# Earlier prefetch and reordered hand-offs around the mixer tail, the output projection, early routing and the start of the expert phase

A Trainium2 kernel in raw Bass, reviewed for correctness before it was run.

## The reference

~~~python
import math
import jax, jax.numpy as jnp
from jax import lax
import numpy as np
D_MODEL = 1024
BATCH = 1
SEQ = 2048
DEPTH = 1
N_MIXERS = 2
N_SSM_LAYERS = (DEPTH + N_MIXERS - 1) // N_MIXERS
N_ATTN_LAYERS = DEPTH // N_MIXERS
SSM_EXPAND = 2
SSM_D_INNER = SSM_EXPAND * D_MODEL
SSM_HEAD_DIM = 64
SSM_HEADS = SSM_D_INNER // SSM_HEAD_DIM
SSM_STATE = 128
SSM_GROUPS = 8
SSM_HEADS_PER_GROUP = SSM_HEADS // SSM_GROUPS
SSM_CONV = 4
SSM_CHUNK = 256
SSM_CONV_DIM = SSM_D_INNER + 2 * SSM_GROUPS * SSM_STATE
SSM_IN_DIM = SSM_D_INNER + SSM_CONV_DIM + SSM_HEADS
ATTN_HEADS = 16
ATTN_HEAD_DIM = D_MODEL // ATTN_HEADS
MOBA_BLOCK = 256
MOBA_TOPK = 3
Q_BLOCK = 128
N_EXPERTS = 32
N_EXPERT_GROUPS = 4
EXPERTS_PER_GROUP = N_EXPERTS // N_EXPERT_GROUPS
TOP_K = 2
D_EXPERT = 512
DEEPNORM_ALPHA = (2.0 * DEPTH) ** 0.25
DEEPNORM_BETA = (8.0 * DEPTH) ** -0.25
LN_EPS = 1e-5
RMS_EPS = 1e-5
NEG_INF = -1e30
kernel_name = "hybrid_ssd_moba_grouped_moe_deepnorm"
def layer_norm(x, g, b):
    xf = x.astype(jnp.float32)
    mu = jnp.mean(xf, -1, keepdims=True)
    var = jnp.mean(jnp.square(xf - mu), -1, keepdims=True)
    return ((xf - mu) * lax.rsqrt(var + LN_EPS) * g + b).astype(x.dtype)
def pad_seq(h, m):
    L = h.shape[1]
    Lp = -(-L // m) * m
    return jnp.pad(h, ((0, 0), (0, Lp - L), (0, 0)))
def causal_depthwise_conv(u, w, bias):
    K = w.shape[0]
    out = lax.conv_general_dilated(u, w[:, None, :], window_strides=(1,), padding=[(K - 1, 0)],
                                   dimension_numbers=('NWC', 'WIO', 'NWC'),
                                   feature_group_count=u.shape[-1])
    return out + bias
def ssd_chunked_scan(xs, dt, a, bm, cm):
    b, Lp, G, R, P = xs.shape
    N = bm.shape[-1]
    nc = Lp // SSM_CHUNK
    def chunks(t):
        return jnp.moveaxis(t.reshape(b, nc, SSM_CHUNK, *t.shape[2:]), 1, 0)
    causal = jnp.tril(jnp.ones((SSM_CHUNK, SSM_CHUNK), dtype=bool))
    def step(state, inp):
        x_c, dt_c, b_c, c_c = inp
        acum = jnp.cumsum(dt_c * a, axis=1)
        seg = acum[:, :, None] - acum[:, None, :]
        decay = jnp.exp(jnp.where(causal[None, :, :, None, None], seg, -jnp.inf))
        w = jnp.einsum('btgn,bsgn->btsg', c_c, b_c)[..., None] * decay * dt_c[:, None]
        y = jnp.einsum('btsgr,bsgrp->btgrp', w, x_c)
        y = y + jnp.einsum('btgn,bgrpn->btgrp', c_c, state) * jnp.exp(acum)[..., None]
        to_end = jnp.exp(acum[:, -1:] - acum) * dt_c
        state = (state * jnp.exp(acum[:, -1])[..., None, None]
                 + jnp.einsum('bsgn,bsgr,bsgrp->bgrpn', b_c, to_end, x_c))
        return state, y
    state0 = jnp.zeros((b, G, R, P, N), jnp.float32)
    _, ys = lax.scan(step, state0, (chunks(xs), chunks(dt), chunks(bm), chunks(cm)))
    return jnp.moveaxis(ys, 0, 1).reshape(b, Lp, G, R, P)
def gated_group_rmsnorm(y, z, w):
    g = y * jax.nn.silu(z.astype(jnp.float32))
    gs = g.reshape(*g.shape[:-1], SSM_GROUPS, -1)
    gs = gs * lax.rsqrt(jnp.mean(gs * gs, -1, keepdims=True) + RMS_EPS)
    return gs.reshape(g.shape) * w
def mamba2_mixer(h, w_in, conv_w, conv_b, dt_bias, a_log, d_skip, norm_w, w_out):
    b, L, _ = h.shape
    hp = pad_seq(h, SSM_CHUNK)
    Lp = hp.shape[1]
    zxbcdt = hp @ w_in
    z, xbc, dt = jnp.split(zxbcdt, [SSM_D_INNER, SSM_D_INNER + SSM_CONV_DIM], axis=-1)
    xbc = jax.nn.silu(causal_depthwise_conv(xbc, conv_w, conv_b)).astype(jnp.float32)
    xs, bm, cm = jnp.split(xbc, [SSM_D_INNER, SSM_D_INNER + SSM_GROUPS * SSM_STATE], axis=-1)
    xs = xs.reshape(b, Lp, SSM_GROUPS, SSM_HEADS_PER_GROUP, SSM_HEAD_DIM)
    bm = bm.reshape(b, Lp, SSM_GROUPS, SSM_STATE)
    cm = cm.reshape(b, Lp, SSM_GROUPS, SSM_STATE)
    dt = jax.nn.softplus(dt.astype(jnp.float32) + dt_bias.astype(jnp.float32))
    dt = dt.reshape(b, Lp, SSM_GROUPS, SSM_HEADS_PER_GROUP)
    a = -jnp.exp(a_log.astype(jnp.float32)).reshape(SSM_GROUPS, SSM_HEADS_PER_GROUP)
    y = ssd_chunked_scan(xs, dt, a, bm, cm)
    y = y + d_skip.astype(jnp.float32).reshape(SSM_GROUPS, SSM_HEADS_PER_GROUP, 1) * xs
    y = gated_group_rmsnorm(y.reshape(b, Lp, SSM_D_INNER), z, norm_w.astype(jnp.float32))
    return (y.astype(h.dtype) @ w_out)[:, :L]
def moba_mixer(h, w_qkv, w_o):
    b, L, _ = h.shape
    hp = pad_seq(h, MOBA_BLOCK)
    Lp = hp.shape[1]
    nb = Lp // MOBA_BLOCK
    nqc = Lp // Q_BLOCK
    topk = min(MOBA_TOPK, nb)
    scale = ATTN_HEAD_DIM ** -0.5
    q, k, v = jnp.split(hp @ w_qkv, 3, axis=-1)
    def heads(t):
        return t.reshape(b, Lp, ATTN_HEADS, ATTN_HEAD_DIM).transpose(0, 2, 1, 3)
    q, k, v = heads(q), heads(k), heads(v)
    kb = k.reshape(b, ATTN_HEADS, nb, MOBA_BLOCK, ATTN_HEAD_DIM)
    vb = v.reshape(b, ATTN_HEADS, nb, MOBA_BLOCK, ATTN_HEAD_DIM)
    kmean = jnp.mean(kb.astype(jnp.float32), axis=3)
    qc = q.reshape(b, ATTN_HEADS, nqc, Q_BLOCK, ATTN_HEAD_DIM).transpose(0, 2, 1, 3, 4)
    def per_batch(args):
        q_b, kb_b, vb_b, km_b = args
        def per_chunk(cargs):
            q_c, ci = cargs
            q_pos = ci * Q_BLOCK + jnp.arange(Q_BLOCK)
            own = (ci * Q_BLOCK) // MOBA_BLOCK
            gate = jnp.einsum('hqd,hnd->hqn', q_c.astype(jnp.float32), km_b)
            past = jnp.arange(nb) < own
            gate = jnp.where(past[None, None, :], gate, NEG_INF)
            _, sel = lax.top_k(gate, topk)
            sel_valid = sel < own
            k_sel = jax.vmap(lambda kh, ih: kh[ih])(kb_b, sel)
            v_sel = jax.vmap(lambda vh, ih: vh[ih])(vb_b, sel)
            s_sel = jnp.einsum('hqd,hqksd->hqks', q_c, k_sel).astype(jnp.float32) * scale
            s_sel = jnp.where(sel_valid[..., None], s_sel, NEG_INF)
            s_sel = s_sel.reshape(ATTN_HEADS, Q_BLOCK, topk * MOBA_BLOCK)
            k_own = lax.dynamic_index_in_dim(kb_b, own, axis=1, keepdims=False)
            v_own = lax.dynamic_index_in_dim(vb_b, own, axis=1, keepdims=False)
            s_own = jnp.einsum('hqd,hsd->hqs', q_c, k_own).astype(jnp.float32) * scale
            k_pos = own * MOBA_BLOCK + jnp.arange(MOBA_BLOCK)
            s_own = jnp.where(k_pos[None, None, :] <= q_pos[None, :, None], s_own, NEG_INF)
            p = jax.nn.softmax(jnp.concatenate([s_sel, s_own], axis=-1), axis=-1)
            p_sel = p[..., :topk * MOBA_BLOCK].reshape(ATTN_HEADS, Q_BLOCK, topk, MOBA_BLOCK)
            p_own = p[..., topk * MOBA_BLOCK:]
            o = (jnp.einsum('hqks,hqksd->hqd', p_sel, v_sel.astype(jnp.float32))
                 + jnp.einsum('hqs,hsd->hqd', p_own, v_own.astype(jnp.float32)))
            return o.astype(h.dtype)
        return lax.map(per_chunk, (q_b, jnp.arange(nqc)))
    o = lax.map(per_batch, (qc, kb, vb, kmean))
    o = o.transpose(0, 1, 3, 2, 4).reshape(b, Lp, D_MODEL)
    return o[:, :L] @ w_o
def grouped_moe(h, w_router, b_router, w_gate, w_up, w_down):
    b, L, D = h.shape
    t = h.reshape(-1, D)
    T = t.shape[0]
    logits = (t @ w_router).astype(jnp.float32) + b_router.astype(jnp.float32)
    probs = jax.nn.softmax(logits, axis=-1)
    pg = probs.reshape(T, N_EXPERT_GROUPS, EXPERTS_PER_GROUP)
    group_score = jnp.sum(lax.top_k(pg, TOP_K)[0], axis=-1)
    g_sel = jnp.argmax(group_score, axis=-1)
    in_group = jnp.take_along_axis(pg, g_sel[:, None, None], axis=1)[:, 0]
    top_p, top_local = lax.top_k(in_group, TOP_K)
    expert_idx = g_sel[:, None] * EXPERTS_PER_GROUP + top_local
    gates = top_p / jnp.sum(top_p, axis=-1, keepdims=True)
    flat_e = expert_idx.reshape(-1)
    order = jnp.argsort(flat_e)
    tok = order // TOP_K
    xs = t[tok]
    sizes = jnp.bincount(flat_e, length=N_EXPERTS).astype(jnp.int32)
    hg = lax.ragged_dot(xs, w_gate, sizes)
    hu = lax.ragged_dot(xs, w_up, sizes)
    ye = lax.ragged_dot(jax.nn.silu(hg) * hu, w_down, sizes)
    ye = ye * gates.reshape(-1)[order][:, None].astype(ye.dtype)
    y = jax.ops.segment_sum(ye, tok, num_segments=T)
    return y.reshape(b, L, D)
def setup_inputs(seed: int = 0) -> dict:
    key = jax.random.key(seed)
    ks = jax.random.split(key, 24)
    f32 = jnp.float32
    D = D_MODEL
    nrm = lambda k, s: jax.random.normal(k, s, f32)
    x = nrm(ks[0], (BATCH, SEQ, D))
    c = nrm(ks[1], (BATCH, D))
    w_ada = nrm(ks[2], (DEPTH, D, 6 * D)) * (0.1 * D ** -0.5)
    b_ada = nrm(ks[3], (DEPTH, 6 * D)) * 0.02
    ln_g = 1.0 + 0.02 * nrm(ks[4], (DEPTH, 2, D))
    ln_b = 0.02 * nrm(ks[5], (DEPTH, 2, D))
    ssm_w_in = nrm(ks[6], (N_SSM_LAYERS, D, SSM_IN_DIM)) * D ** -0.5
    ssm_conv_w = nrm(ks[7], (N_SSM_LAYERS, SSM_CONV, SSM_CONV_DIM)) * SSM_CONV ** -0.5
    ssm_conv_b = 0.02 * nrm(ks[8], (N_SSM_LAYERS, SSM_CONV_DIM))
    dt0 = jnp.exp(jax.random.uniform(ks[9], (N_SSM_LAYERS, SSM_HEADS), f32)
                  * (math.log(0.1) - math.log(0.001)) + math.log(0.001))
    ssm_dt_bias = dt0 + jnp.log(-jnp.expm1(-dt0))
    ssm_a_log = jnp.log(jax.random.uniform(ks[10], (N_SSM_LAYERS, SSM_HEADS), f32, 1.0, 16.0))
    ssm_d = 1.0 + 0.1 * nrm(ks[11], (N_SSM_LAYERS, SSM_HEADS))
    ssm_norm_w = 1.0 + 0.02 * nrm(ks[12], (N_SSM_LAYERS, SSM_D_INNER))
    ssm_w_out = nrm(ks[13], (N_SSM_LAYERS, SSM_D_INNER, D)) * (SSM_D_INNER ** -0.5 * DEEPNORM_BETA)
    qkv_scale = jnp.concatenate([jnp.ones((2 * D,), f32), jnp.full((D,), DEEPNORM_BETA, f32)])
    attn_w_qkv = nrm(ks[14], (N_ATTN_LAYERS, D, 3 * D)) * D ** -0.5 * qkv_scale
    attn_w_o = nrm(ks[15], (N_ATTN_LAYERS, D, D)) * (D ** -0.5 * DEEPNORM_BETA)
    w_router = nrm(ks[16], (D, N_EXPERTS)) * D ** -0.5
    b_router = 0.01 * nrm(ks[17], (N_EXPERTS,))
    moe_w_gate = nrm(ks[18], (DEPTH, N_EXPERTS, D, D_EXPERT)) * D ** -0.5
    moe_w_up = nrm(ks[19], (DEPTH, N_EXPERTS, D, D_EXPERT)) * D ** -0.5
    moe_w_down = nrm(ks[20], (DEPTH, N_EXPERTS, D_EXPERT, D)) * (D_EXPERT ** -0.5 * DEEPNORM_BETA)
    return {"x": x, "c": c, "w_ada": w_ada, "b_ada": b_ada, "ln_g": ln_g, "ln_b": ln_b,
            "ssm_w_in": ssm_w_in, "ssm_conv_w": ssm_conv_w, "ssm_conv_b": ssm_conv_b,
            "ssm_dt_bias": ssm_dt_bias, "ssm_a_log": ssm_a_log, "ssm_d": ssm_d,
            "ssm_norm_w": ssm_norm_w, "ssm_w_out": ssm_w_out,
            "attn_w_qkv": attn_w_qkv, "attn_w_o": attn_w_o,
            "w_router": w_router, "b_router": b_router,
            "moe_w_gate": moe_w_gate, "moe_w_up": moe_w_up, "moe_w_down": moe_w_down}
def reference(x, c, w_ada, b_ada, ln_g, ln_b, ssm_w_in, ssm_conv_w, ssm_conv_b, ssm_dt_bias,
              ssm_a_log, ssm_d, ssm_norm_w, ssm_w_out, attn_w_qkv, attn_w_o, w_router, b_router,
              moe_w_gate, moe_w_up, moe_w_down):
    cs = jax.nn.silu(c)
    for i in range(DEPTH):
        mod = cs @ w_ada[i] + b_ada[i]
        sh1, sc1, g1, sh2, sc2, g2 = jnp.split(mod, 6, axis=-1)
        hm = x * (1.0 + sc1[:, None]) + sh1[:, None]
        j = i // N_MIXERS
        if i % N_MIXERS == 0:
            y = mamba2_mixer(hm, ssm_w_in[j], ssm_conv_w[j], ssm_conv_b[j], ssm_dt_bias[j],
                             ssm_a_log[j], ssm_d[j], ssm_norm_w[j], ssm_w_out[j])
        else:
            y = moba_mixer(hm, attn_w_qkv[j], attn_w_o[j])
        x = layer_norm(DEEPNORM_ALPHA * x + (1.0 + g1[:, None]) * y, ln_g[i, 0], ln_b[i, 0])
        hm = x * (1.0 + sc2[:, None]) + sh2[:, None]
        y = grouped_moe(hm, w_router, b_router, moe_w_gate[i], moe_w_up[i], moe_w_down[i])
        x = layer_norm(DEEPNORM_ALPHA * x + (1.0 + g2[:, None]) * y, ln_g[i, 1], ln_b[i, 1])
    return x
_drawn_inputs = setup_inputs
def setup_inputs(seed=0):
    import zlib
    import numpy as np
    out = dict(_drawn_inputs(seed))
    spreads = {}
    factors = {}
    for name, (base, spread) in spreads.items():
        noise = np.random.default_rng([zlib.crc32(name.encode()), seed]).standard_normal(out[name].shape)
        drawn = base * np.exp(spread * noise) if base else spread * noise
        out[name] = __import__('jax').numpy.asarray(drawn.astype(out[name].dtype))
    for name, factor in factors.items():
        out[name] = (out[name] * factor).astype(out[name].dtype)
    return out
~~~

## The kernel before

This version passed the check below.

Parts that the change does not touch are left out, as marked.

~~~python
from contextlib import ExitStack
from dataclasses import dataclass
import concourse.bass as bass
from concourse import mybir
F32 = mybir.dt.float32
F32R = mybir.dt.float32r
I32 = mybir.dt.int32
ALU = mybir.AluOpType
ACT = mybir.ActivationFunctionType
AX = mybir.AxisListType
P = 128
D = 1024
SEQ = 2048
KK = D // P
TT = SEQ // P
DI = 2048
GROUPS = 8
STATE = 128
HEADS = 32
RH = HEADS // GROUPS
HD = 64
GW = RH * HD
SPAN = 512
SPANS = SEQ // SPAN
SUBS = SPAN // P
STEPS = GROUPS * SPANS
XBC = DI
COL_B = XBC + DI
COL_C = COL_B + GROUPS * STATE
COL_DT = COL_C + GROUPS * STATE
TAPS = 4
CONV = 4
PARTS = CONV + 1
EXPERTS = 32
EGROUPS = 4
EPG = EXPERTS // EGROUPS
FE = 512
ALPHA = 2.0 ** 0.25
EPS = 1e-5
MAXT = 64
NTAB = MAXT + 2
EARLY = 13
YTILES = DI // P
SLOT = (0, 1, 2, 0, 1, 2, 3, 0, 1, 2, 3, 0, 1, 2, 3, 0)
BY_POOL = (0, 2)
OUT_RING = 8
def in_loop(i, low=0, high=1 << 30):
    return not isinstance(i, int) or low <= i < high
def constants(nc, k, ctx):
# ... lines 50 to 148 left out
def experts_buffers(k, ctx):
# ... lines 150 to 152 left out
    E = EXPERTS
# ... lines 154 to 226 left out
def mixer_steps(nc, k, first, out):
    with ExitStack() as ctx:
# ... lines 229 to 232 left out
        PIECES = CONV + 2
        RAW = 2
        BASES = (COL_B, COL_C, XBC, XBC + P, 0, P)
        STRIDES = (STATE, STATE, GW, GW, GW, GW)
        PAR = (2, 3, 0, 1)
        SLICES, XR, HR = 2 * KK, 4, 5
        LINKS, ACTS = 15, 5
# ... lines 240 to 312 left out
        def of_block(n, b):
            return k.tab[:, n, :].rearrange("p (g n) -> p g n", g=GROUPS)[:, :, SUBS * RH * b:SUBS * RH * (b + 1)]
        def by_group(ap):
            return ap.rearrange("p (g n) -> p g n", g=GROUPS)
        def heads_of(row):
# ... lines 318 to 344 left out
        LAST = STEPS - 1
        SPG = SUBS * SPANS
# ... lines 347 to 353 left out
        def _(sp):
# ... lines 355 to 360 left out
            def inputs(i):
# ... lines 362 to 366 left out
                sp.dma_start(hm[i % 2][:].rearrange("p s k t -> p (s k t)").bitcast(F32), k.hmd[i % SPANS]
                             ).then_inc(hm_in[i % 2], 16)
            def rows(i):
                if i < SPANS:
                    sp.wait_ge(row_ready, i + 1)
# ... lines 372 to 378 left out
            def store(j, h):
                sp.wait_ge(yt_out, 2 * j + h + 1)
                g, t = j // SPANS, SUBS * (j % SPANS) + 2 * h
                for a in range(2):
                    sp.dma_start(k.ytd[t + a, :, 2 * g:2 * g + 2, :], yt[h][:, a]).then_inc(y_stored[h], 16)
            def ada_load(n):
                sp.wait_ge(ada_done, n)
# ... lines 386 to 407 left out
            def load_w(n):
                if n == 0:
                    sp.wait_ge(w_lo_s, PIECES * GROUPS)
                if n == 2:
                    sp.wait_ge(zmm, 2 * LAST)
# ... lines 413 to 416 left out
                sp.dma_start(o.wraw[SLOT[n]][:], k.d["w_out"][n * P:(n + 1) * P, :]).then_inc(o.wo_in[SLOT[n]], 16)
            def load_y(i, half):
                if 2 * i + half:
                    sp.wait_ge(o.lo_done, 2 * i + half)
# ... lines 421 to 444 left out
            for n in range(HR):
                sp.wait_ge(piece_out[n], 16 * ((2 * KK - n + HR - 1) // HR))
            rows(0)
            for b in range(2):
                sp.dma_start(k.hmd[b], hm[b][:].rearrange("p s k t -> p (s k t)").bitcast(F32)
                             ).then_inc(saved[b], 16)
            sp.wait_ge(zero_set, 1)
            for i in range(STEPS + 1):
# ... lines 453 to 455 left out
                if i == LAST:
# ... lines 457 to 459 left out
                    for h in range(2):
                        sp.wait_ge(y_stored[h], 32 * (STEPS - SPANS + 1))
                    load_y(0, 0)
                if i >= 2:
                    store(i - 2, 1)
                if i == LAST:
                    load_w(3)
                    load_y(0, 1)
                    load_w(4)
                if i < STEPS:
                    if q == 0:
                        if g:
                            piece(PIECES * g + PIECES - 1)
                    if q == 1:
                        clear(g)
                        if g + 1 < GROUPS:
                            for m in range(RAW):
                                piece(PIECES * (g + 1) + m)
                    if q == SPANS - 1 and g + 1 < GROUPS:
                        for m in range(RAW, CONV):
                            piece(PIECES * (g + 1) + m)
                    if i:
                        rows(i)
                    if q == SPANS - 1 and g + 1 < GROUPS:
                        piece(PIECES * (g + 1) + CONV)
                if i == STEPS:
                    for n in range(11, YTILES):
                        load_w(n)
                    load_y(1, 1)
                if i >= 1:
                    store(i - 1, 0)
                if 1 <= i < STEPS:
                    ada_load(i)
                if i == LAST:
                    load_w(5)
                    load_y(1, 0)
                    for n in range(6, 11):
                        load_w(n)
            sp.wait_ge(o.rows_out, 16)
            sp.wait_ge(gt, 2 * STEPS)
            sp.dma_start(k.g1[:], k.adad[0].partition_broadcast(P)).then_inc(out_sems.row_in, 16)
            for row, source, piece_low in ((k.b2, k.adad[1], 12), (k.a1, k.d["ln_g"][0], 13),
                                           (k.b1, k.d["ln_b"][0], 14), (k.a2, k.adad[2], 15)):
                wait_low(sp, o, piece_low)
                sp.dma_start(row[:], source.partition_broadcast(P)).then_inc(out_sems.row_in, 16)
            store(LAST, 1)
            sp.wait_ge(zero_out, 16 * GROUPS)
            for h in range(2):
                sp.wait_ge(y_stored[h], 32 * STEPS)
        @block.gpsimd
        def _(pool):
            def products(j, h):
                part = cols(j, 2 * h, 2)
                pool.wait_ge(xs_out, 2 * j + h + 1)
                if j >= 1:
                    pool.wait_ge(ymm, 4 * j + 2 * h - 2)
                nc.gpsimd.tensor_tensor(heads(xdt, h), heads(xw, h),
                                        k.tab[:, 0, part].unsqueeze(2).to_broadcast([P, 2 * RH, HD]), ALU.mult
                                        ).then_inc(xdt_done, 1)
                if j >= 1:
                    pool.wait_ge(stmm, updates(4 * j + 2 * h - 2))
                nc.gpsimd.tensor_tensor(heads(xend, h), heads(xw, h),
                                        k.tab[:, 3, part].unsqueeze(2).to_broadcast([P, 2 * RH, HD]), ALU.mult
                                        ).then_inc(xend_done, 1)
                pool.wait_ge(xdt_done, 2 * j + h + 1)
                pool.wait_ge(xend_done, 2 * j + h + 1)
                g = j // SPANS
                xv = xw[:, 2 * h:2 * h + 2].rearrange("p a (r q) -> p a r q", r=RH)
                nc.gpsimd.tensor_tensor(xv, xv, k.drow[:, RH * g:RH * g + RH].unsqueeze(1).unsqueeze(3)
                                        .to_broadcast([P, 2, RH, HD]), ALU.mult).then_inc(xd_done, 1)
            def gate(j, h):
# ... lines 531 to 562 left out
        def _(pe):
            def unit(i, m, half):
                n, b = CONV * i + m, i % 2
                if half == 0:
# ... lines 567 to 570 left out
                    if i % SPANS == 0:
                        pe.wait_ge(w_lo_s, PIECES * (i // SPANS) + m + 1)
                    if n >= 2:
                        pe.wait_ge(pj_read, 2 * (n - 1))
# ... lines 575 to 581 left out
            def unit_z(i, a):
                b, h = i % 2, a // 2
                if a == 0 and i % SPANS == 0:
                    pe.wait_ge(w_lo_s, PIECES * (i // SPANS + 1))
                if a % 2 == 0 and 2 * i + h:
                    pe.wait_ge(zs_done, 2 * i + h)
# ... lines 588 to 791 left out
        def _(act):
# ... lines 793 to 836 left out
            def out_y(j, h):
                act.wait_ge(yn_tr, 2 * j + h + 1)
                if j:
                    act.wait_ge(y_stored[h], 32 * j)
                nc.scalar.copy(yt[h][:].rearrange("p a m t -> p (a m t)"), tx[:]).then_inc(yt_out, 1)
            def squares(j, h):
# ... lines 843 to 854 left out
            def hm_high(b, first, last):
                for p in range(KK * b + first, KK * b + last):
                    kk = p % KK
                    if b != 1:
                        act.wait_ge(x_in[p % XR], 16 * (p // XR + 1))
                        act.wait_ge(slice_added, KK if b else kk + 1)
                        nc.scalar.activation(xq[p % XR][:], xq[p % XR][:], ACT.Identity, bias=mcol[:, kk:kk + 1],
                                             scale=mcol[:, KK + kk:KK + kk + 1]).then_inc(full, 1)
# ... lines 863 to 1048 left out
        def _(dve):
            def low(n):
                dve.wait_ge(w_hi_s, n + 1)
                nc.vector.tensor_tensor(w_lo[n % PIECES], raw[n % RAW][:], w_hi[n % PIECES].bitcast(F32), ALU.subtract
# ... lines 1053 to 1393 left out
        out_projection(nc, k, o, x, out_sems, of_mixer, block, first, Tail(
            ymm=(ymm, SUBS * STEPS), yn_tr=(yn_tr, 2 * STEPS), y_done=(y_done, 2 * STEPS), gt=(gt, 2 * STEPS),
            yt_out=(yt_out, 2 * STEPS), gm_done=(gm_done, STEPS),
            y_stored=[(y, 32 * STEPS) for y in y_stored]))
        experts(nc, k, x, o, w, block, first, out_sems, out, of_projection)
def projection_semaphores(k):
# ... lines 1400 to 1407 left out
def out_projection(nc, k, o, x, e, of_mixer, block, first, tail):
    HALF = YTILES // 2
# ... lines 1410 to 1412 left out
    E, NE = EXPERTS, TT * EXPERTS
# ... lines 1414 to 1418 left out
    eq = flat[:, 0:NE]
    gs, gh, i1 = (flat[:, (2 * E + n * EGROUPS) * EARLY:(2 * E + (n + 1) * EGROUPS) * EARLY] for n in range(3))
    row_in, mix, rb_in, p_ready, exp_done, eq_ready, pos_mm, chain = (
        e.row_in, e.mix, e.rb_in, e.p_ready, e.exp_done, e.eq_ready, e.pos_mm, e.chain)
    wr_in, t_done, r_done, bn_done, mv_done, ve_done, rstd_done, nmr_done = (
        e.wr_in, e.t_done, e.r_done, e.bn_done, e.mv_done, e.ve_done, e.rstd_done, e.nmr_done)
    xn_done, xa_out, ha_done, h2_done, h2_out, tr_done, ht_done, lg_mm, xm_done, xa_done, x_in = (
        e.xn_done, e.xa_out, e.ha_done, e.h2_done, e.h2_out, e.tr_done, e.ht_done, e.lg_mm, e.xm_done, e.xa_done, e.x_in)
    def loop(eng, step, extra=0):
        step(0, 0)
        step(1, 1)
        with eng.Fori(1, TT // 2 - 1) as h:
            step(2 * h, 0)
            step(2 * h + 1, 1)
        for i in range(TT - 2, TT + extra):
            step(i, i % 2)
    def probs(n):
        return flat[:, 0:n * E] if n == EARLY else flat[:, NE:NE + n * E]
    def others(n):
        return flat[:, n * E:2 * n * E] if n == EARLY else flat[:, NE + n * E:NE + 2 * n * E]
    @block.sync
    def _(sp):
        def load_y(i, half):
            sp.wait_ge(lo_done, 2 * i + half)
            sp.dma_start(yraw[:], k.ytd[bass.ds(i, 1)].rearrange("a p m t -> (a p) m t")
                         [:, half * HALF:(half + 1) * HALF, :]).then_inc(y_in, 16)
        def step(i, b):
            if in_loop(i, 1, TT - 1):
                load_y(i + 1, 0)
            if in_loop(i, 1) and not in_loop(i, 2):
                load_y(i + 1, 1)
            if not in_loop(i, 1):
                sp.wait_ge(*tail.ymm)
                sp.wait_ge(*tail.y_stored[0])
            if in_loop(i, 1):
                sp.wait_ge(xa_out, 16 * i)
            sp.dma_start(r[:], k.d["x"].rearrange("(a p) n -> a p n", p=P)[bass.ds(i, 1)]
                         .rearrange("a p n -> (a p) n")).then_inc(x_in, 16)
            if in_loop(i, 2, TT - 1):
                load_y(i + 1, 1)
        sp.wait_ge(*tail.y_done)
        sp.dma_start(wr[:], k.d["w_router"].rearrange("(kk p) e -> p kk e", p=P)).then_inc(wr_in, 16)
        sp.dma_start(rb[:], k.d["b_router"].partition_broadcast(P)).then_inc(rb_in, 16)
        loop(sp, step)
        sp.wait_ge(o_mm, 2 * TT)
        for q in range(x.PIECES):
            sp.dma_start(x.raw[q][:], first_weights(k, q)).then_inc(x.loaded[q], 16)
        sp.wait_ge(xm_done, TT)
        sp.dma_start(x.g2[:], k.adad[3].partition_broadcast(P)).then_inc(x.g2_in, 16)
    @block.gpsimd
    def _(pool):
        def step(i, b):
# ... lines 1471 to 1482 left out
    def _(pe):
# ... lines 1484 to 1491 left out
        def turn(j):
            pe.wait_ge(h2_done, j + 1)
            if in_loop(j, 1):
                pe.wait_ge(ht_done, 2 * j)
            else:
                pe.wait_ge(*tail.y_done)
            for n in range(2):
# ... lines 1499 to 1512 left out
        def step(i, b):
# ... lines 1514 to 1519 left out
            if here:
# ... lines 1521 to 1523 left out
                products(b, 0)
            if isinstance(i, int) and i == TT:
                rank(0, EARLY)
            behind = isinstance(i, int) and i in (1, TT - 1)
            if before and not behind:
                turn(i - 1)
            if here:
                products(b, 1)
            if isinstance(i, int) and i == EARLY + 2:
                logits(EARLY)
            if behind:
                turn(i - 1)
            if before and not (isinstance(i, int) and i == EARLY + 1):
                logits(i - 1)
        def rank(t0, t1):
            pe.wait_ge(eq_ready, 1 if t0 == 0 else 2)
            if t0 == 0:
                pe.wait_ge(t_done, 2 * (TT - 1))
                nc.tensor.matmul(position[:], k.below[:], eq, start=True, stop=False, skip_group_check=True)
            else:
                nc.tensor.matmul(position[:, t0 * E:], k.below[:], eq[:, t0 * E:], start=False, stop=False,
                                 skip_group_check=True)
# ... lines 1546 to 1554 left out
        loop(pe, step, 1)
        rank(EARLY, TT)
    @block.scalar
    def _(act):
        def split_half(i, b, half):
            act.wait_ge(y_in, 16 * (2 * i + half + 1))
            if half == 0 and in_loop(i, 2):
                act.wait_ge(o_mm, 2 * (i - 1))
            nc.scalar.copy(yhi[b][half][:], yraw[:]).then_inc(hi_done, 1)
        def split(i, b):
            for half in range(2):
                split_half(i, b, half)
        def step(i, b):
            j = i - 1
            if in_loop(i, 1) and not in_loop(i, 2):
                split(i + 1, 1 - b)
            if in_loop(j, 0, TT):
                act.wait_ge(nmr_done, j + 1)
                nc.scalar.activation(r[:], r[:], ACT.Identity, bias=nmr[:], scale=rstd[:]).then_inc(xn_done, 1)
                act.wait_ge(h2_done, j + 1)
                if in_loop(j, 1, TT):
                    act.wait_ge(h2_out, 16 * j)
                act.dma_start(k.h2d[bass.ds(j * P, P), :], h2[:]).then_inc(h2_out, 16)
                if isinstance(j, int) and j == TT - 1:
                    first_high(0)
                    first_high(1)
                if in_loop(j, 1, TT):
                    act.wait_ge(lg_mm, j)
                if isinstance(j, int) and j == TT - 2:
                    power(0, EARLY)
                if not in_loop(j, 1):
                    act.wait_ge(*tail.y_stored[1])
                for n in range(2):
                    act.wait_ge(tr_done, 2 * j + n + 1)
                    nc.scalar.copy(h2t[:, 4 * n:4 * n + 4, :].rearrange("p q t -> p (q t)"), tp[n][:]
                                   ).then_inc(ht_done, 1)
                if isinstance(j, int) and j == TT - 1:
                    power(1, TT - EARLY)
                    first_high(2)
                    first_high(3)
                act.wait_ge(xa_done, j + 1)
                act.dma_start(k.xad[bass.ds(j, 1)].rearrange("a p n -> (a p) n"), r[:]).then_inc(xa_out, 16)
            if in_loop(i, 2, TT - 1):
                split(i + 1, 1 - b)
        def first_high(q):
            act.wait_ge(x.loaded[q], 16)
            nc.scalar.copy(x.hi[q][:], x.raw[q][:]).then_inc(x.hi_done[q], 1)
        def power(r, n):
            act.wait_ge(p_ready, r + 1)
            p = probs(n)
            nc.scalar.activation(p, p, ACT.Exp).then_inc(exp_done, 1)
        loop(act, step, 1)
        first_high(4)
        first_high(5)
    @block.vector
    def _(dve):
        def low_half(i, b, half):
            dve.wait_ge(hi_done, 2 * i + half + 1)
            nc.vector.tensor_tensor(ylo[b][half][:], yraw[:], yhi[b][half][:].bitcast(F32), ALU.subtract
                                    ).then_inc(lo_done, 1)
        def low(i, b):
            for half in range(2):
                low_half(i, b, half)
        def mix_rows():
            for y in tail.y_stored:
                dve.wait_ge(*y)
            dve.wait_ge(*tail.ymm)
# ... lines 1622 to 1631 left out
        def tile(j, jb):
# ... lines 1633 to 1636 left out
                dve.wait_ge(o_mm, 2 * j + n + 1)
                nc.vector.tensor_tensor(h2[:, n * 512:(n + 1) * 512], op[jb][n][:],
                                        k.g1[:, n * 512:(n + 1) * 512], ALU.mult).then_inc(t_done, 1)
            dve.wait_ge(x_in, 16 * (j + 1))
            dve.wait_ge(t_done, 2 * (j + 1))
            nc.vector.scalar_tensor_tensor(out=r[:], in0=r[:], scalar=ALPHA, in1=h2[:], op0=ALU.mult,
                                           op1=ALU.add).then_inc(r_done, 1)
            dve.wait_ge(r_done, j + 1)
            for n in range(2):
                nc.vector.bn_stats(bst[:, n, :], r[:, n * 512:(n + 1) * 512]).then_inc(bn_done, 1)
            dve.wait_ge(bn_done, 2 * (j + 1))
            dve.sem_inc(k.passed, 1)
            nc.vector.bn_aggr(mv[:], bst[:].rearrange("p a b -> p (a b)")).then_inc(mv_done, 1)
            dve.wait_ge(mv_done, j + 1)
            nc.vector.tensor_scalar(ve[:], mv[:, 1:2], EPS, None, ALU.add).then_inc(ve_done, 1)
            dve.wait_ge(rstd_done, j + 1)
            nc.vector.scalar_tensor_tensor(out=nmr[:], in0=mv[:, 0:1], scalar=-1.0, in1=rstd[:], op0=ALU.mult,
                                           op1=ALU.mult).then_inc(nmr_done, 1)
            dve.wait_ge(xn_done, j + 1)
            nc.vector.tensor_tensor(h2[:], r[:], k.a2[:], ALU.mult).then_inc(ha_done, 1)
            dve.wait_ge(ha_done, j + 1)
            nc.vector.tensor_tensor(h2[:], h2[:], k.b2[:], ALU.add).then_inc(h2_done, 1)
        def step(i, b):
            if in_loop(i, 1) and not in_loop(i, 2):
                low(i + 1, 1 - b)
                mix_rows()
            if in_loop(i, 1):
                tile(i - 1, 1 - b)
            if isinstance(i, int) and i == TT - 1:
                choose(0, 0, EARLY)
            if in_loop(i, 2, TT - 1):
                low(i + 1, 1 - b)
        count = [0]
        v = nc.vector
        def link(ins):
            count[0] += 1
            ins.then_inc(chain, 1)
            dve.wait_ge(chain, count[0])
        def over(ap, n, m):
            return ap.unsqueeze(2).to_broadcast([P, n, m])
        def along(ap, n, m):
            return ap.unsqueeze(1).to_broadcast([P, n, m])
        def rows(ap, m):
            return ap.rearrange("p (n m) -> p n m", m=m)
        def first_max(values, m, n, w, idx, hot):
            link(v.tensor_reduce(m, values, AX.X, ALU.max))
            link(v.tensor_tensor(hot, values, over(m, n, w), ALU.is_equal))
            c = rows(cand[:, 0:n * w], w)
            link(v.scalar_tensor_tensor(out=c, in0=hot, scalar=-float(EPG), in1=along(k.tidx[:, 0:w], n, w),
                                        op0=ALU.mult, op1=ALU.add))
            link(v.tensor_reduce(idx, c, AX.X, ALU.min))
            link(v.tensor_scalar(idx, idx, float(EPG), None, ALU.add))
            link(v.tensor_tensor(hot, along(k.tidx[:, 0:w], n, w), over(idx, n, w), ALU.is_equal))
        def choose(r, t0, n):
# ... lines 1691 to 1699 left out
            g4 = n * EGROUPS
            a1, a2, ix, sums, hot = (t[:, 0:g4] for t in (m1, m2, i1, gs, gh))
            link(v.tensor_tensor(rows(p, E), rows(lgP[:, part], E), along(rb[:], n, E), ALU.add))
            link(v.tensor_reduce(m, rows(p, E), AX.X, ALU.max))
            v.tensor_tensor(rows(p, E), rows(p, E), over(m, n, E), ALU.subtract).then_inc(p_ready, 1)
            dve.wait_ge(exp_done, r + 1)
            link(v.tensor_reduce(s, rows(p, E), AX.X, ALU.add))
            link(v.reciprocal(s, s))
            link(v.tensor_tensor(rows(p, E), rows(p, E), over(s, n, E), ALU.mult))
            first_max(rows(p, EPG), a1, g4, EPG, ix, rows(oh1, EPG))
            link(v.scalar_tensor_tensor(out=pm, in0=oh1, scalar=-4.0, in1=p, op0=ALU.mult, op1=ALU.add))
            first_max(rows(pm, EPG), a2, g4, EPG, ix, rows(oh2, EPG))
            link(v.tensor_tensor(sums, a1, a2, ALU.add))
            first_max(rows(sums, EGROUPS), m, n, EGROUPS, s, rows(hot, EGROUPS))
            for oh in (oh1, oh2):
                link(v.tensor_tensor(rows(oh, EPG), rows(oh, EPG), over(hot, g4, EPG), ALU.mult))
            if r == 0:
                link(v.memset(eq[:, n * E:], 0.0))
            v.tensor_tensor(eq[:, part], oh1, oh2, ALU.add).then_inc(eq_ready, 1)
            for a, g in ((a1, ga), (a2, gb)):
                link(v.tensor_tensor(a, a, hot, ALU.mult))
                link(v.tensor_reduce(g, rows(a, EGROUPS), AX.X, ALU.add))
            link(v.tensor_tensor(s, ga, gb, ALU.add))
            link(v.reciprocal(s, s))
# ... lines 1724 to 1735 left out
def experts(nc, k, x, o, w, block, first, arrived, out, behind):
    FQ, GU, PIECES = x.FQ, x.GU, x.PIECES
    raw, hi, lo, ix, xg, ye, g2 = x.raw, x.hi, x.lo, x.ix, x.xg, x.ye, x.g2
    xt_hi, xt_lo, ht_hi, ht_lo, th, a, h = x.xt_hi, x.xt_lo, x.ht_hi, x.ht_lo, x.th, x.a, x.h
    E = EXPERTS
# ... lines 1741 to 1753 left out
    (ix_ready, x_tr, xt_hi_done, xt_lo_done, th_done, a_done, h_done, h_tr, ht_hi_done, ht_lo_done, ye_done) = (
        sem(n) for n in ("ix_ready x_tr xt_hi_done xt_lo_done the_done a_done h_done h_tr ht_hi_done ht_lo_done "
                         "ye_done").split())
    def loop(eng, step):
# ... lines 1758 to 1766 left out
    def _(sp):
        def load(t, pieces):
            if in_loop(t, 1):
                e = sp.value_load(k.tile_expert[0:1, bass.ds(t, 1)], min_val=0, max_val=EXPERTS - 1)
                fresh = sp.value_load(k.fresh[0:1, bass.ds(t, 1)], min_val=0, max_val=1)
            else:
                e = 0
            for q in pieces:
                if q < GU:
                    w = k.d["w_gate" if q < 2 else "w_up"][bass.ds(e, 1)]
                    w = w.rearrange("e (kk p) f -> p (e kk) f", p=P)[:, (q % 2) * 4:(q % 2) * 4 + 4, :]
                else:
                    w = k.d["w_down"][bass.ds(e, 1)]
                    w = w.rearrange("e (kk p) f -> p (e kk) f", p=P)[:, :, (q - GU) * 512:(q - GU + 1) * 512]
                if in_loop(t, 1):
                    sp.wait_ge(lo_done[q], t)
                    sp.dma_start(raw[q][:], w, cond=fresh > 0).then_inc(loaded[q], 16)
                else:
                    sp.dma_start(raw[q][:], w).then_inc(loaded[q], 16)
        def step(t, b):
            load(t + 1, range(GU))
            if in_loop(t, 1):
                load(t, range(GU, PIECES))
        sp.wait_ge(x_in[0], 16)
        sp.wait_ge(ids_mm, 1)
        for row, source in ((w.lng, k.d["ln_g"][1]), (w.lnb, k.d["ln_b"][1])):
            sp.dma_start(row[:], source.partition_broadcast(P)).then_inc(w.row_in, 16)
        sp.wait_ge(arrived.xa_out, 16 * TT)
        sp.dma_start(w.xa[0][:], k.xad[0]).then_inc(w.xa_in[0], 16)
        last = loop(sp, step)
        for n in range(1, OUT_RING):
            if n % 2:
                sp.wait_ge(lo_done[(n - 1) // 2], 2 * last + 3)
                sp.sem_inc(k.passed, 1)
            sp.dma_start(w.xa[n][:], k.xad[n]).then_inc(w.xa_in[n], 16)
    def low_part(eng, v, q, t):
        if in_loop(t, 1):
            eng.wait_ge(used[q], t)
        eng.wait_ge(hi_done[q], t + 1)
        v.tensor_tensor(lo[q][:], raw[q][:], hi[q][:].bitcast(F32), ALU.subtract).then_inc(lo_done[q], 1)
    @block.gpsimd
    def _(pool):
        def fetch(t, b):
            if in_loop(t, 2):
                pool.wait_ge(x_tr, 2 * (t - 1))
                pool.sem_inc(k.passed, 1)
            nc.gpsimd.tensor_copy(ix[b][:], k.ids[:, bass.ds(t, 1)]).then_inc(ix_ready, 1)
            pool.wait_ge(ix_ready, t + 1)
            pool.sem_inc(k.passed, 1)
            nc.gpsimd.indirect_dma_start(out=xg[b][:], out_offset=None, in_=k.h2d[:],
                                         in_offset=bass.IndirectOffsetOnAxis(ap=ix[b][:], axis=0)
                                         ).then_inc(x_in[b], 16)
        def step(t, b):
            fetch(t + 2, b)
            low_part(pool, nc.gpsimd, 3, t + 1)
            if in_loop(t, 1):
                low_part(pool, nc.gpsimd, 5, t)
        pool.wait_ge(arrived.h2_out, 16 * TT)
        pool.wait_ge(ids_ready, 1)
        pool.sem_inc(k.passed, 1)
        fetch(0, 0)
        fetch(1, 1)
        last = loop(pool, step)
        for b in range(2):
            pool.wait_ge(x_in[b], 16 * (last + 2))
            pool.sem_inc(k.passed, 1)
        for b in range(2):
            pool.wait_ge(ye_out[b], 16 * (last + 1))
            pool.sem_inc(k.passed, 1)
    @block.tensor
    def _(pe):
        def turn(t, b):
            pe.wait_ge(x_in[b], 16 * (t // 2 + 1))
            if in_loop(t, 1):
                pe.wait_ge(xt_lo_done, 2 * t)
# ... lines 1842 to 1862 left out
        def step(t, b):
# ... lines 1864 to 1866 left out
            for q in range(GU):
                pe.wait_ge(lo_done[q], t + 1)
                products(gp if q < 2 else up, xt_hi, xt_lo, 4 * (q % 2), q, q % 2 == 0, q % 2 == 1)
            turn(t + 1, 1 - b)
            if in_loop(t, 1):
# ... lines 1872 to 1894 left out
    def _(act):
# ... lines 1896 to 1907 left out
        def store(t, b):
            act.wait_ge(ye_done, 2 * (t + 1))
            act.dma_start(k.ysd[bass.ds(t * P, P), :], ye[b][:]).then_inc(ye_out[b], 16)
        def step(t, b):
            high_part(0, t + 1)
# ... lines 1913 to 1922 left out
            if in_loop(t, 1):
                act.wait_ge(used[PIECES - 1], t)
            nc.scalar.activation(ht_hi[:].rearrange("p q t -> p (q t)"), hp[:], ACT.Copy, scale=0.5
                                 ).then_inc(ht_hi_done, 1)
# ... lines 1927 to 1938 left out
    def _(dve):
# ... lines 1940 to 1953 left out
        def step(t, b):
# ... lines 1955 to 1975 left out
            if in_loop(t, 1):
                dve.wait_ge(used[PIECES - 1], t)
            nc.vector.scalar_tensor_tensor(out=ht_lo[:].rearrange("p q t -> p (q t)"), in0=hp[:], scalar=0.5,
                                           in1=ht_hi[:].rearrange("p q t -> p (q t)").bitcast(F32),
# ... lines 1980 to 1982 left out
        def link(ins):
            count[0] += 1
            ins.then_inc(chain, 1)
            dve.wait_ge(chain, count[0])
        def over(ap, n, m):
            return ap.unsqueeze(2).to_broadcast([P, n, m])
        def along(ap, n, m):
            return ap.unsqueeze(1).to_broadcast([P, n, m])
        def rows(ap, m):
            return ap.rearrange("p (n m) -> p n m", m=m)
        link(v.tensor_scalar(nt_i[:], total[:, 0:E], float(P - 1), None, ALU.add))
        link(v.tensor_scalar(nt_i[:], nt_i[:], 7, None, ALU.arith_shift_right))
# ... lines 1995 to 1997 left out
        link(v.tensor_scalar(base[:], base[:], float(P), None, ALU.mult))
        link(v.tensor_tensor(rows(cand, E), rows(position[:], E), along(base[:], TT, E), ALU.add))
        for c, oh in enumerate((k.oh1, k.oh2)):
            link(v.tensor_tensor(pm, cand, oh[:], ALU.mult))
            link(v.tensor_reduce(slf[:, c * TT:(c + 1) * TT], rows(pm, E), AX.X, ALU.add))
        link(v.tensor_copy(sl_i[:], slf[:]))
        v.tensor_scalar(tok1[:], k.tok[:], 1.0, None, ALU.add).then_inc(chain, 1)
# ... lines 2005 to 2008 left out
        v.tensor_copy(pf[:], p_i[:]).then_inc(chain, 1)
        v.tensor_copy(tf[:], t_i[:]).then_inc(chain, 1)
        count[0] += 2
        dve.wait_ge(chain, count[0])
        for c in range(2):
            own = slice(c * TT, (c + 1) * TT)
            link(v.tensor_tensor(marks[c][:], along(k.tidx[:, 0:NTAB], TT, NTAB), over(tf[:, own], TT, NTAB),
                                 ALU.is_equal))
            v.tensor_tensor(marks[c][:], marks[c][:].bitcast(F32), over(tok1[:], TT, NTAB), ALU.mult).then_inc(marks_done, 1)
            if c:
                dve.wait_ge(arrived.xa_done, TT)
            for n in range(2):
                half = pf[:, c * TT + 8 * n:c * TT + 8 * n + 8]
                v.tensor_tensor(lanes[c][n], along(k.tidx[:], 8, P), over(half, 8, P), ALU.is_equal
                                ).then_inc(lanes_done, 1)
        link(v.tensor_scalar(cmp[:], end[:], k.tok[:, 0:1], None, ALU.is_le))
        link(v.tensor_reduce(te[:, 0:1], cmp[:], AX.X, ALU.add))
        link(v.tensor_scalar(before[:], k.tok[:, 0:1], -1.0, None, ALU.add))
        link(v.tensor_scalar(cmp[:], end[:], before[:], None, ALU.is_le))
        link(v.tensor_reduce(te[:, 1:2], cmp[:], AX.X, ALU.add))
        link(v.tensor_scalar(te[:], te[:], float(E - 1), None, ALU.min))
        v.tensor_tensor(te[:, 1:2], te[:, 0:1], te[:, 1:2], ALU.not_equal).then_inc(te_done, 1)
        link(v.tensor_scalar(lp_i[:], end[0:1, E - 1:E], -1.0, None, ALU.add))
        link(v.tensor_scalar(k.last_pair[0:1, :], lp_i[:], 1, None, ALU.arith_shift_right))
        low_part(dve, nc.vector, 3, 0)
        low_part(dve, nc.vector, 4, 0)
        dve.wait_ge(ids_mm, 1)
        v.tensor_scalar(k.ids[:], yp[0][:, 0:NTAB], -1.0, 0.0, ALU.add, ALU.max).then_inc(ids_ready, 1)
        dve.wait_ge(te_mm, 1)
        link(v.tensor_copy(k.tile_expert[0:1, :], yp[1][0:1, 0:NTAB]))
        v.tensor_copy(k.fresh[0:1, :], yp[1][0:1, P:P + NTAB]).then_inc(table_ready, 1)
        low_part(dve, nc.vector, 5, 0)
        xt_low(0)
        for c, slots in enumerate((k.slot_a, k.slot_b)):
            link(v.tensor_copy(slots[:], sl_i[:, c * TT:(c + 1) * TT]))
        dve.wait_ge(x.g2_in, 16)
        last = loop(dve, step)
        for n in range(2):
            result(2 * last + 1, 1, n)
    w.used.extend(x_in)
    k.used = w.used
    output(nc, k, w, block, out, [s for s in behind if s not in x_in])
def output(nc, k, w, block, out, behind):
    R = OUT_RING
    lng, lnb, ya, yb, xa, r, o, sq = w.lng, w.lnb, w.ya, w.yb, w.xa, w.r, w.o, w.sq
    total, nmean, spread, rstd, ve = w.total, w.nmean, w.spread, w.rstd, w.ve
    sem = k.semaphore
    (dg_done, ms_done, r_done, nm_done, sq_done, ve_done, rstd_done, og_done) = (
        sem(n) for n in "diag_done msum_done r2_done nm_done sq2_done ve2s rstd2s og_done".split())
    both, dga, dgb = w.both, w.dga, w.dgb
    o_done = w.o_done
    ya_in, yb_in = ([sem(f"{n}{s}") for s in range(R)] for n in ("ya_in", "yb_in"))
    xa_in, row_in = w.xa_in, w.row_in
    stored = [sem(f"stored{b}") for b in range(4)]
    @block.sync
    def _(sp):
# ... lines 2065 to 2078 left out
    def _(pool):
        def fetch(i):
            if i >= R:
                pool.wait_ge(ms_done, i - R + 1)
                pool.sem_inc(k.passed, 1)
            for slots, y, arrived in ((k.slot_a, ya, ya_in), (k.slot_b, yb, yb_in)):
                nc.gpsimd.indirect_dma_start(out=y[i % R][:], out_offset=None, in_=k.ysd[:],
                                             in_offset=bass.IndirectOffsetOnAxis(ap=slots[:, i:i + 1], axis=0)
                                             ).then_inc(arrived[i % R], 16)
        for i in range(R // 2):
# ... lines 2089 to 2169 left out
class Kit:
    def __init__(self, nc, d, ctx):
        self.nc, self.d, self.ctx = nc, d, ctx
        self.used, self.semaphores = [], ctx
        def scratch(name, shape, dt=F32):
            return nc.dram_tensor(name, shape, dt, kind="Internal").ap()
# ... lines 2176 to 2213 left out
    def makers(self, ctx):
        nc = self.nc
        return (lambda name, shape, dt=F32: ctx.enter_context(nc.sbuf_tensor(name, shape, dt)),
                lambda name, shape: ctx.enter_context(nc.psum_tensor(name, shape, F32)),
                self.semaphore)
    def semaphore(self, name):
        self.used.append(self.semaphores.enter_context(self.nc.semaphore(name)))
# ... lines 2221 to 2250 left out
def kernel(**inputs):
# ... lines 2252 to 2256 left out
    for name, a in laid_out(inputs).items():
        arrays[f"in_{name}"] = a
        d[name] = nc.dram_tensor(f"in_{name}", a.shape, mybir.dt.from_np(a.dtype), kind="ExternalInput").ap()
    out = nc.dram_tensor("out", (SEQ, D), F32, kind="ExternalOutput").ap()
# ... lines 2261 to 2264 left out
~~~

## The change

The change shortens waits at three phase boundaries. The first half of y tile 2 is loaded at the end of the mixer instead of in step 1 of the projection, and the row mixing on the Vector engine fills the gap between the two residual halves of that tile. The early softmax exponent no longer waits behind a logits matmul it does not need. At the start of the expert phase the token ids are produced before the low weight parts, and the first two gathers take their row numbers straight from the id table.

~~~diff
--- before.py
+++ after.py
@@ -502,8 +502,11 @@
                                            (k.b1, k.d["ln_b"][0], 14), (k.a2, k.adad[2], 15)):
                 wait_low(sp, o, piece_low)
                 sp.dma_start(row[:], source.partition_broadcast(P)).then_inc(out_sems.row_in, 16)
             store(LAST, 1)
+            for h in range(2):
+                sp.wait_ge(y_stored[h], 32 * (STEPS - SPANS + 2))
+            load_y(2, 0)
             sp.wait_ge(zero_out, 16 * GROUPS)
             for h in range(2):
                 sp.wait_ge(y_stored[h], 32 * STEPS)
         @block.gpsimd
@@ -1442,9 +1445,9 @@
             sp.wait_ge(lo_done, 2 * i + half)
             sp.dma_start(yraw[:], k.ytd[bass.ds(i, 1)].rearrange("a p m t -> (a p) m t")
                          [:, half * HALF:(half + 1) * HALF, :]).then_inc(y_in, 16)
         def step(i, b):
-            if in_loop(i, 1, TT - 1):
+            if in_loop(i, 2, TT - 1):
                 load_y(i + 1, 0)
             if in_loop(i, 1) and not in_loop(i, 2):
                 load_y(i + 1, 1)
             if not in_loop(i, 1):
@@ -1577,12 +1580,12 @@
                 act.dma_start(k.h2d[bass.ds(j * P, P), :], h2[:]).then_inc(h2_out, 16)
                 if isinstance(j, int) and j == TT - 1:
                     first_high(0)
                     first_high(1)
+                if isinstance(j, int) and j == TT - 2:
+                    power(0, EARLY)
                 if in_loop(j, 1, TT):
                     act.wait_ge(lg_mm, j)
-                if isinstance(j, int) and j == TT - 2:
-                    power(0, EARLY)
                 if not in_loop(j, 1):
                     act.wait_ge(*tail.y_stored[1])
                 for n in range(2):
                     act.wait_ge(tr_done, 2 * j + n + 1)
@@ -1657,10 +1660,11 @@
             dve.wait_ge(ha_done, j + 1)
             nc.vector.tensor_tensor(h2[:], h2[:], k.b2[:], ALU.add).then_inc(h2_done, 1)
         def step(i, b):
             if in_loop(i, 1) and not in_loop(i, 2):
-                low(i + 1, 1 - b)
+                low_half(i + 1, 1 - b, 0)
                 mix_rows()
+                low_half(i + 1, 1 - b, 1)
             if in_loop(i, 1):
                 tile(i - 1, 1 - b)
             if isinstance(i, int) and i == TT - 1:
                 choose(0, 0, EARLY)
@@ -1809,13 +1813,14 @@
         def fetch(t, b):
             if in_loop(t, 2):
                 pool.wait_ge(x_tr, 2 * (t - 1))
                 pool.sem_inc(k.passed, 1)
-            nc.gpsimd.tensor_copy(ix[b][:], k.ids[:, bass.ds(t, 1)]).then_inc(ix_ready, 1)
-            pool.wait_ge(ix_ready, t + 1)
-            pool.sem_inc(k.passed, 1)
+                nc.gpsimd.tensor_copy(ix[b][:], k.ids[:, bass.ds(t, 1)]).then_inc(ix_ready, 1)
+                pool.wait_ge(ix_ready, t - 1)
+                pool.sem_inc(k.passed, 1)
+            rows = ix[b][:] if in_loop(t, 2) else k.ids[:, t:t + 1]
             nc.gpsimd.indirect_dma_start(out=xg[b][:], out_offset=None, in_=k.h2d[:],
-                                         in_offset=bass.IndirectOffsetOnAxis(ap=ix[b][:], axis=0)
+                                         in_offset=bass.IndirectOffsetOnAxis(ap=rows, axis=0)
                                          ).then_inc(x_in[b], 16)
         def step(t, b):
             fetch(t + 2, b)
             low_part(pool, nc.gpsimd, 3, t + 1)
@@ -2029,16 +2034,15 @@
         link(v.tensor_scalar(te[:], te[:], float(E - 1), None, ALU.min))
         v.tensor_tensor(te[:, 1:2], te[:, 0:1], te[:, 1:2], ALU.not_equal).then_inc(te_done, 1)
         link(v.tensor_scalar(lp_i[:], end[0:1, E - 1:E], -1.0, None, ALU.add))
         link(v.tensor_scalar(k.last_pair[0:1, :], lp_i[:], 1, None, ALU.arith_shift_right))
-        low_part(dve, nc.vector, 3, 0)
-        low_part(dve, nc.vector, 4, 0)
         dve.wait_ge(ids_mm, 1)
         v.tensor_scalar(k.ids[:], yp[0][:, 0:NTAB], -1.0, 0.0, ALU.add, ALU.max).then_inc(ids_ready, 1)
         dve.wait_ge(te_mm, 1)
         link(v.tensor_copy(k.tile_expert[0:1, :], yp[1][0:1, 0:NTAB]))
         v.tensor_copy(k.fresh[0:1, :], yp[1][0:1, P:P + NTAB]).then_inc(table_ready, 1)
-        low_part(dve, nc.vector, 5, 0)
+        for q in range(3, PIECES):
+            low_part(dve, nc.vector, q, 0)
         xt_low(0)
         for c, slots in enumerate((k.slot_a, k.slot_b)):
             link(v.tensor_copy(slots[:], sl_i[:, c * TT:(c + 1) * TT]))
         dve.wait_ge(x.g2_in, 16)
~~~

## The check

The check is the build for the chip, then a run in the instruction-level simulator with its race detector on. The run must end, and the outputs must be finite and agree with the reference within bounds. The ways it can end:

A. it passes
B. a data race: two accesses to the same memory (SBUF, PSUM or DRAM) that nothing orders, a PSUM bank conflict among them
C. a semaphore race: a wait that different increments can meet, or an increment or clear that is not ordered with a wait and can change what the wait sees
D. deadlock or hang: instructions wait on each other for ever, whether the build finds the cycle, the simulator stops, or the run times out
E. NaN or inf turns up in an output or on the way
F. wrong values: finite, but they differ from the reference by more than the check allows
G. a read of memory that was never written or still holds another tile's data, or an access out of bounds
H. the build refuses the kernel: no space, an operand or instruction that the hardware rules do not allow, or a check of the builder such as low-precision accumulation
I. the chip stops the program with an error

## The review, before the run

**Prefetch of y tile 2.** `load_y(2, 0)` leaves projection step 1, since the guard is now `in_loop(i, 2, TT - 1)`, and follows `store(LAST, 1)`.
- Coverage: the mixer loads (0,0) to (2,0), step 1 loads (2,1), and steps 2 to 14 load both halves of tiles 3 to 15. Each half is loaded once, in the old order, so `y_in` reaches 16·(2i+half+1) as before.
- DRAM: tile 2 is written by steps with `j % SPANS == 0`, h = 1, the last being j = 28. That needs `y_stored[1]` ≥ 32·29, and the code waits for 32·30.
- The count is unambiguous. `out_y(j, h)` waits `y_stored[h]` ≥ 32·j before refilling `yt`, so `store(j+1, h)` cannot be issued until `store(j, h)` has landed. Both 16-count DMAs of a pair are therefore included.
- `yraw`: the load waits `lo_done` ≥ 4. Each low half follows its `hi_done`, so both readers have finished.
- Deadlock: the fourth low half needs `load_y(1, 1)`, already issued. Everything the sync engine does afterwards in the mixer is a wait, so no cycle is visible.

**`low_half`, `mix_rows`, `low_half`.** `lo_done` still counts 5, then 6. The sync engine needs 5 for `load_y(2, 1)`, and gets it before `mix_rows`. The mixing waits explicitly for both final `y_stored` counts and `ymm`; its rows were queued earlier.

One ordering becomes weaker. `y_in` = 80 used to follow the sync engine's waits for the final `y_stored` counts, and now does not. Only `mix_rows` runs in that window, because `low_half(…, 1)` restores the order before `tile(0)`. `yraw` may also now be filling during `mix_rows`. A scratch operand there that shares memory with `yraw` would race. Its body is not shown, which makes this the least trusted place. `hi_done` = 5 still follows `o_mm` ≥ 2 and the scalar engine's whole mixer program.

**`power(0, EARLY)` before `lg_mm`.** It touches only `probs(EARLY)` in SBUF, ordered by `p_ready`.
- `choose(0, …)` runs after `tile(14)`, which needs `xn_done` = 15. The scalar engine issues that activation before `power`.
- Logits 0 to 12 finish by tensor step 13 and need only `ht_done` = 26.
- The `lg_mm` wait still precedes the `h2t` overwrite it protects. No new cycle appears.

**Gathers.** For t ≥ 2 the copies number t−1 by fetch t, matching `pool.wait_ge(ix_ready, t - 1)` (t = 2 gives 1).
- Tiles 0 and 1 use `k.ids[:, t:t + 1]` after `ids_ready` and a `sem_inc`. The shown code writes `k.ids` once.
- The strided column form matches `slots[:, i:i + 1]` in the output stage.
- Reuse of `ix[b]` at t = 4 is covered by `x_tr` ≥ 6, which implies gather 2 landed.
- `k.ids` must be of an integer dtype. Its declaration is not shown, but `tile_expert`, filled from PSUM in the same way, is read by `value_load`.

**Low parts 3 to 5 later.** `ids_mm` and `te_mm` depend on marks, lanes and `te_done`, all issued earlier, not on `lo_done`.
- Pieces 3 and 5 pass from the Vector engine to Pool at t = 1. Pool waits `used[q]` ≥ 1, and PE gives that only after consuming t = 0, so the shared `lo_done[q]` stays ordered.
- `raw[3]` and `raw[4]` reload only after `lo_done[q]` ≥ 1.
- `x_in[0]` no longer implies low parts 3 and 4. The loads it gates (`lng`, `lnb`, `xa[0]`) are issued while the expert buffers stay live, so they must not share those pieces.
- The reads of `yp[0]` and `yp[1]` now precede `lo_done[3]` and `lo_done[4]`, which strengthens PSUM bank order.

**Numerics.** No arithmetic changed.

Chances: A 80, B 7, C 2, D 4, E 1, F 2, G 1, H 3, I 0.

Forecast: A

## The result

The version passed the check. It also gave the right result on a Trainium2 chip.

## Which parts matter

Each of these was run through the same check:

- the change without its part at lines 506 to 506 (from `sp.wait_ge(zero_out, 16 * GROUPS)`) of the kernel before: deadlocked ("DeadlockException: Deadlock detected! / simulate(): machine quiescent with 7 timeline(s) still parked — deadlock: /   core 0 I-17110: parked on SemWait { wait: SyncWait { sync_type: semaphore, id: 112, ant_name: Some("ylo_done"), wait_mode: sem_ge_imm, wait_value: Some(5), wait_reg: None }, receive_overhead_ns: 0 }")
- the change without its part at lines 1446 to 1446 (from `if in_loop(i, 1, TT - 1):`) of the kernel before: failed with a data race ("RaceCondition: Single-core race (core 0) / WRITE(yraw) without proper synchronization with prior op WRITE(yraw) that updates y_in to 80, but this WRITE only waited on y_in >= 64. Both are SDMA packets (numbered per (queue, engine) ring, over the whole run, in the order their producers registered them): prior is packets on HWDGE queue of SP (qSPDynamicHW) engines 0,1,2,3,4,5,6,7,8,9,10,11,12,13,14,15 (#374 on engine 0); current is packets on HWDGE queue of SP (qSPDynamicHW) engines 0,1,2,3,4,5,6,7,8,9,10,11,12,13,14,15 (#378 on engine 0): same ring (engin")
- the change without its part at lines 1813 to 1817 (from `nc.gpsimd.tensor_copy(ix[b][:], k.ids[:, bass.ds(t, 1)]).then_inc(ix_r`) of the kernel before: passed the check

## Why

**The prefetch and its guard are one change.** `yraw` is a single buffer, and `load_y(i, half)` protects it with `sp.wait_ge(lo_done, 2 * i + half)`. The first load of tile 2 needs `lo_done` ≥ 4, meaning the Vector engine has subtracted all four halves of tiles 0 and 1. Each subtraction follows its `hi_done`, so both readers are finished.

The next load, (2,1), needs 5, and 5 is reached only after `y_in` reached 80. So one load at a time is in flight on `y_in`. This matters because the Trainium skill's page "DMA: Bandwidth & Descriptors" says two DMAs in flight on one semaphore can satisfy a wait before the first has fully landed.

Two runs show what half of the change does.
- **Without the new load** (part at line 506), tile 2's first half is never loaded. In the sync engine's step 1, `load_y(i + 1, 1)` waits for `lo_done` ≥ 5. That comes from the Vector engine's first half subtraction of tile 2, which waits for `hi_done` ≥ 5. The scalar engine's copy for it waits for `y_in` ≥ 80, while four loads give 64. The only later loads stand in the sync engine's code behind its own wait. The tool reports a deadlock with a wait on `ylo_done` for 5.
- **Without the new guard** (part at line 1446), (2,0) is loaded twice. The second copy again needs only `lo_done` ≥ 4, already true, so it can write `yraw` under the first. The tool reports a write that "only waited on y_in >= 64" after one that takes it to 80.

**The DRAM side has slack.** `load_y(2, 0)` reads columns 0 to 7, which are groups 0 to 3. For tile 2 they are written by stores with `j % SPANS == 0` and h = 1, the last at j = 12. At `i == LAST` the sync engine already waited for 32·29 on both `y_stored` semaphores. The new wait for 32·30 is stronger than the data needs.

**The split around `mix_rows`.** The order `low_half`, `mix_rows`, `low_half` keeps `lo_done` at 5, then 6. The value 5 still comes before `mix_rows`, so (2,1) can load during it. `mix_rows` waits for the final `y_stored` and `ymm` counts itself. Part of its body is left out, so that none of its operands shares memory with `yraw` rests on the clean race-detector run.

**`power(0, EARLY)`.** It waits for `p_ready`, which comes from `choose(0, 0, EARLY)` after `tile(14)`. That tile needs `xn_done` = 15, given by the scalar engine before `power`. Early routing needs logits 0 to 12. The tensor engine defers logits 13 to its step 15, and the old `lg_mm` ≥ 14 wait included them. That wait still stands before the `h2t` copies. Moving it behind them would leave the `h2t` copies without that explicit wait; not run.

**Gathers.** Copies now start at t = 2, and `ix_ready` ≥ t − 1 counts them: 1 at t = 2. Keeping t + 1 would ask for 3 when only one copy had been issued, and Pool would stop there; not run. Tiles 0 and 1 read `k.ids` after `ids_ready`. Restoring the old form of this part alone passed, so the rest of the change passes without it.

**Low parts.** Moving pieces 3 and 4 behind `ids_ready` and the table copies leaves each `lo_done[q]` with one increment for t = 0. Pool's next one, for pieces 3 and 5, waits for `used[q]` ≥ 1.

The evidence does not isolate the `mix_rows` split, the `power` move or the low-part move, and it does not show any gain in time.

## On a chip

A simulator pass leaves open whether real DMA and engine timing would expose an ordering the model accepts. Here a Trainium2 run also gave the right result, as stated with the outcome. That does not cover other inputs or show whether the kernel became faster; nothing shown speaks to either.

## The review in hindsight

The forecast was right. The deciding step was the load count: "Each half is loaded once, in the old order, so `y_in` reaches 16·(2i+half+1) as before", together with the `lo_done` ≥ 4 check on `yraw`. Both failing runs break the first of these facts, one by dropping a load and one by doubling it.

The `power` and gather counts were also worked with numbers, and the rest of the change passed without the gather part.

One point could be tighter: the review's last writer, j = 28, is right for the whole of tile 2, and the review credits the new wait for 32·30. The moved load reads only half 0, groups 0 to 3, whose last writer for this tile is j = 12. The mixer's `sp.wait_ge(y_stored[h], 32 * (STEPS - SPANS + 1))` at `i == LAST` already covers the whole tile. The conclusion stands, but the new wait is not what makes the read safe.

The place named as least trusted, `mix_rows` overlapping the refill of `yraw`, caused no reported race. Its operands are still not all visible.

## What to carry to other kernels

When a load moves from one phase to an earlier one, count the loads per buffer and per semaphore over both phases. A missing load can leave a later wait on the same engine unreachable, and a duplicated one can pass the same threshold twice and overwrite a buffer in flight. Where each load has its own wait count on a shared semaphore, as on `y_in` here, check that each load's wait implies the previous load has fully landed, because the Trainium skill's DMA page says a semaphore shared by two DMAs in flight can satisfy a wait too early.
